# A change to a kernel

A Trainium2 kernel in raw Bass. Each change is traced through the code before it is run; then its result is given, and at the end why.

## The inputs

From the reference program:

~~~python
D_MODEL = 2048
BATCH = 1
SEQ = 512
DEPTH = 2
GRID_W = 64
CTX_LEN = 256
D_MIX = D_MODEL
D_CONV = D_MIX // 4
D_ATTN = D_MIX // 2
D_POOL = D_MIX // 4
N_HEADS = 8
V_DIM = D_ATTN // N_HEADS
QK_DIM = V_DIM // 2
ATTN_SCALE = QK_DIM ** -0.5
Q_BLOCK = 128
CONV_W = 3
POOL_WINDOWS = (2, 4, 8, 16)
N_POOL_GROUPS = 4
POOL_GROUP = D_POOL // N_POOL_GROUPS
ROPE_THETA = 10000.0
LN_EPS = 1e-5
RMS_EPS = 1e-5
DEEPNORM_ALPHA = (2 * DEPTH) ** 0.25
DEEPNORM_BETA = (8 * DEPTH) ** -0.25
SPLIT_SIZES = (D_CONV, D_CONV, D_CONV, D_CONV, D_ATTN, D_ATTN, D_ATTN, D_ATTN, D_POOL, D_POOL)
SPLIT_POINTS = tuple(int(s) for s in np.cumsum(SPLIT_SIZES)[:-1])
D_IN = sum(SPLIT_SIZES)
ATT_K_OFF = 4 * D_CONV + D_ATTN
ATT_V_END = 4 * D_CONV + 3 * D_ATTN
DEPTH_2 = 1
D_MIX_2 = D_MODEL
HEAD_DIM = 64
D_ATTN_2 = D_MIX_2 // 2
D_CONV_2 = D_MIX_2 - D_ATTN_2
N_Q_HEADS = D_ATTN_2 // HEAD_DIM
N_KV_HEADS = 4
GQA_GROUP = N_Q_HEADS // N_KV_HEADS
D_KV = N_KV_HEADS * HEAD_DIM
def setup_inputs(seed=0):
    out = dict(first_inputs(seed))
    for name, value in second_inputs(seed + 1).items():
        if name != "x":
            out[name + "_2"] = value
    return out
def setup_inputs(seed=0):
    import zlib
    import numpy as np
    out = dict(_drawn_inputs(seed))
    spreads = {}
    factors = {'ctx': 4.619,
     'b_mod': 6.473,
     'lam_q1': 8.0,
     'lam_k1': 8.0,
     'lam_q2': 8.0,
     'lam_k2': 8.0,
     'subln_g': 52.34,
     'pool_scale': 58.128,
     'sinks_2': 21.111,
     'rel_bias_2': 3.016}
    for name, (base, spread) in spreads.items():
        noise = np.random.default_rng([zlib.crc32(name.encode()), seed]).standard_normal(out[name].shape)
        drawn = base * np.exp(spread * noise) if base else spread * noise
        out[name] = __import__('jax').numpy.asarray(drawn.astype(out[name].dtype))
    for name, factor in factors.items():
        out[name] = (out[name] * factor).astype(out[name].dtype)
    return out
~~~

## The kernel

This version passes the check below. Parts that the changes do not touch are left out, as marked.

~~~python
import math
from contextlib import ExitStack
import numpy as np
import concourse.bass as bass
from concourse import mybir
F32 = mybir.dt.float32
F32R = mybir.dt.float32r
BF16 = mybir.dt.bfloat16
ALU = mybir.AluOpType
ACT = mybir.ActivationFunctionType
AX_X = mybir.AxisListType.X
P = 128
D = 2048
KT = D // P
SEQ, CTX = 512, 256
# ... lines 16 to 18 left out
PAD = max(WINDOWS) // 2
# ... lines 20 to 24 left out
BLOCK = 128
NEG = -3.0e38
MC = 512
MOD_KT = 2
MOD_TILES = KT // MOD_KT
MOD_COLS = MC // P
# ... lines 31 to 57 left out
M0_SLOTS = 4
# ... lines 59 to 69 left out
MOD_PARTS = 2 * MOD_TILES
MOD_LAYER = (0, 0, 1, 1, 2)
FIRST_OUT = {"c": [*range(11), 12, 13, 14, 11, 15], "a": [*range(11), 12, 13, 14, 15, 11]}
class At:
    def __init__(self, c, k=0, i=0):
        if isinstance(i, int):
            c, k, i = c + k * i, 0, 0
        self.c, self.k, self.i = c, k, i
    def __add__(self, n):
        return At(self.c + n, self.k, self.i)
    def __sub__(self, n):
        return self + -n
    @property
    def odd(self):
        assert self.k % 2 == 0
        return self.c % 2
    @property
    def half(self):
        assert self.k % 2 == 0
        return At(self.c // 2, self.k // 2, self.i)
    def times(self, n):
        return At(self.c * n, self.k * n, self.i)
    @property
    def val(self):
        return self.i * self.k + self.c if self.k else self.c
def build(nc, A, out):
    with ExitStack() as ctx:
        def sb(name, cols, dt=F32, rows=P):
# ... lines 98 to 101 left out
        def sem(name, credit=0):
            s = ctx.enter_context(nc.semaphore(name))
            credits[id(s)] = credit
            return s
# ... lines 106 to 112 left out
        xy = sb("xy", KT * SEQ)
# ... lines 114 to 117 left out
        ev = [sb(f"ev{n}", SEQ) for n in range(4)]
        evt = sb("evt", SEQ)
        work = sb("work", 4608)
        qb = sb("qb", SEQ)
        kb = sb("kb", CTX + 384)
        with nc.sbuf_tensor("c_ctx_row", [P, D], F32) as c_ctx_row:
# ... lines 124 to 129 left out
        modc = sb("modc", 5 * 48)
        csil = sb("csil", 48)
        ident = sb("ident", P)
        ones = sb("ones", P)
        edge = sb("edge", 4 * 16)
        lam = sb("lam", 2 * 8)
        sink = sb("sink", 16)
        small = sb("small", 32)
        msum = sb("msum", 2 * MOD_PARTS)
# ... lines 139 to 141 left out
        S = psum("S", 2048)
# ... lines 143 to 147 left out
        bias_row = kb[0:16, CTX:CTX + 384]
        mslot = (mraw[:, 0:MOD_KT * MC], mraw[:, MOD_KT * MC:])
        csil0 = rope[:, 0:KT * 32]
        mod0_sums, mod0_cols = misc, pv
        x_quarters = tuple(t.rearrange("p (k t) -> p k t", t=SEQ) for t in (gates[:, 0:4 * SEQ], c_ctx_row[:, 0:4 * SEQ]))
# ... lines 153 to 165 left out
        TOKENS = (slice(0, SEQ // 2), slice(SEQ // 2, SEQ))
# ... lines 167 to 180 left out
        y_pool_d = dram("y_pool_d", (P, 4, SEQ))
        m0_landed = [sem(f"m0_landed{n}") for n in range(4)]
        m0_used = sem("m0_used")
        m0_row = sem("m0_row")
# ... lines 185 to 191 stand in the diff
        u_evac = sem("u_evac")
        y_pre = sem("y_pre")
        y_pool_st = sem("y_pool_st")
        y_pool_ld = sem("y_pool_ld")
# ... lines 196 to 215 left out
        consts = sem("consts")
        rope_land = sem("rope_land")
        late_consts = sem("late_consts")
        setup_act = sem("setup_act")
        setup_dve = sem("setup_dve")
        setup_pe = sem("setup_pe")
# ... lines 222 to 291 left out
        def shown(s, n):
            n = (n if isinstance(n, At) else At(n)) + credits[id(s)]
            assert n.c > 0 or n.k, "a wait for nothing"
            return n.val
        def grant(eng, *sems):
            for s in sems:
                eng.sem_inc(s, credits[id(s)])
        def vec(name, c=0, n=1):
            a = VEC_AT[name]
            return vecs[:, bass.ds(c + a, n)]
# ... lines 302 to 318 left out
        UPPER = KT * CTX
# ... lines 320 to 323 left out
        def early_place(q):
            at = UPPER * (q % 2)
# ... lines 326 to 372 left out
        def _(sp):
            def load(j, src):
                sp.wait_ge(lo_done, shown(lo_done, (j - 1).times(2)))
                sp.dma_start(raw[:, j.odd * D:(j.odd + 1) * D], src).then_inc(raw_landed[j.odd], 16)
            def stream(phase, w, t0):
# ... lines 378 to 380 left out
                        load(j_at(phase, i, p), w[bass.ds(i * tiles + (t0 + p), 1)])
                if n_iter == 1:
                    body(0)
# ... lines 384 to 404 stand in the diff
                s = e % M0_SLOTS
                if e >= M0_SLOTS:
                    sp.wait_ge(m0_used, shown(m0_used, e - M0_SLOTS + 1))
                sp.dma_start(xy[:, s * D:(s + 1) * D], A["wm0"][e:e + 1]).then_inc(m0_landed[s], 16)
# ... lines 409 to 412 left out
            loop(sp, 1, N_CONV, cconv)
# ... lines 414 to 423 left out
            at = 0
# ... lines 425 to 429 left out
            for h, first, last, done, n in ((0, 0, 8, x_ready, x_at + 8), (0, 8, KT, pool_out, KT - POOL_FIRST),
# ... lines 431 to 434 left out
                sp.wait_ge(done, shown(done, n))
                if done is pool_out:
                    sp.wait_ge(x_ready, shown(x_ready, x_at + POOL_FIRST))
                sp.dma_start(out[:, first:last, TOKENS[h]], xy3[:, first:last, TOKENS[h]]).then_inc(out_st, 16)
            sp.wait_ge(out_st, shown(out_st, 6 * 16))
        @block.gpsimd
        def _(pool):
            def mods(phase, i, tiles=range(MOD_TILES), per=MOD_TILES):
                sets, col = MOD_OF[phase]
                first = (3 * D // MC * MOD_LAYER[sets[0]] + col // MOD_COLS - 2 * D // MC) * MOD_TILES
                for t in tiles:
                    m = At(CHUNK0[phase] * MOD_TILES + t, per, i)
                    pool.wait_ge(mod_used, shown(mod_used, m - 1))
                    pool.sem_inc(pool_step, 1)
                    pool.dma_start(mraw[:, m.odd * MOD_KT * MC:(m.odd + 1) * MOD_KT * MC],
                                   A["wm"][bass.ds(i * per + (first + t), 1)]).then_inc(mraw_landed[m.odd], 16)
            def store_bias(n):
                pool.dma_start(bias_d[2 * n * P * 384:2 * (n + 1) * P * 384].rearrange("(h q n) -> h q n", q=P, n=384),
                               bias_row[2 * n:2 * (n + 1), :].unsqueeze(1).broadcast_to([2, P, 384])).then_inc(bias_st, 16)
            def head_step(c):
                def load_v(i, waits=True):
                    l = PASS[c] - 1
                    if waits:
                        pool.wait_ge(pv_done, shown(pv_done, At(8 * PASS[c], 1, i)))
                        pool.sem_inc(pool_step, 1)
                    pool.dma_start(vtok[:, SEQ:SEQ + CTX], v_ctx[l][bass.ds(i, 1)]).then_inc(v_ld, 16)
                def step(i, attn=True, attn2=True):
                    if c == "c":
                        mods("chead", i, range(MOD_TILES // 4), MOD_TILES // 4)
                    else:
                        mods(c + "head", i, range(2))
                        if attn:
                            pool.wait_ge(qk_ready, shown(qk_ready, At(8 * PASS[c], 1, i)))
                            pool.sem_inc(pool_step, 1)
                        pool.dma_start(k_raw, k_ctx[PASS[c] - 1][bass.ds(i, 1)]).then_inc(k_ld, 16)
                        mods(c + "head", i, range(2, MOD_TILES))
                    if c == "c":
                        pool.wait_ge(qk_ready, shown(qk_ready, At(1, 1, i)))
                        pool.sem_inc(pool_step, 1)
                        pool.dma_start(k_ctx[0][bass.ds(i, 1)], kb[:, 0:CTX]).then_inc(k_st, 16)
                        pool.wait_ge(vt_evac, shown(vt_evac, At(1, 1, i)))
                        pool.sem_inc(pool_step, 1)
                        pool.dma_start(v_ctx[0][bass.ds(i, 1)], vtok[:, 0:CTX]).then_inc(v_st, 16)
                        return
                    if attn:
                        load_v(i - 1, waits=attn2)
# ... lines 481 to 487 stand in the diff
                    load_v(N_HEADS - 1)
                    for n in range(N_HEADS - 2, N_HEADS):
                        store_bias(n)
# ... lines 491 to 494 left out
            def pool_weights(l):
                pool.dma_start(work[:, POOLW:POOLW + 512], A["pool_w"][l]).then_inc(pool_w_land, 16)
            def residual(c, phase, x):
                T = TOK.get(c, SEQ)
                def body(i, begun=False):
                    for p in range(4):
# ... lines 501 to 507 left out
                        pool.sem_inc(pool_step, 1)
                        pool.dma_start((qb, kb)[p % 2][:, 0:T],
                                       x[:, bass.ds(i * 4 + p, 1), :]).then_inc(xin_land[p % 2], 16)
                        if phase == "cout":
                            k = i * 4 + p
                            if k < KT // 2:
                                pool.dma_start(early_x(k), A["xT"][:, k]).then_inc(early_x_land, 16)
                            else:
                                pool.dma_start(late_x(k), A["xT"][:, k]).then_inc(x_land, 16)
# ... lines 517 to 519 left out
                elif phase == "aout":
# ... lines 521 to 523 left out
                    loop(pool, 0, 4, body)
            def store(c, dst, count):
                pool.wait_ge(x_ready, shown(x_ready, count))
                pool.dma_start(dst, xy3 if c != "c" else xy[:, KT * CTX:].rearrange("p (k t) -> p k t", t=CTX))\
                    .then_inc(x_st, 16)
            grant(pool, rest_done)
            pool.dma_start(vecs[:], A["vecs"]).then_inc(vecs_land, 16)
            for dst, src in ((ident[:], A["ident"]), (ev[2][:], A["lam"].partition_broadcast(P)),
                             (sink[:], A["sinks"].partition_broadcast(P)),
                             (ev[3][0:32, 0:16], A["rel_bias"]), (ev[3][0:32, 16:400], A["onehot"]),
                             (bias_row[:], A["negmask"])):
                pool.dma_start(dst, src).then_inc(consts, 16)
            pool.dma_start(edge[:], A["edge"]).then_inc(late_consts, 16)
            def c_row(v):
                for h in range(2):
                    row = csil_d[v:v + 1, P // 2 * h:P // 2 * (h + 1), :].rearrange("o p k -> (o p k)")
                    pool.dma_start(c_rows[v][h], row.partition_broadcast(P)).then_inc(c_land, 16)
            pool.wait_ge(setup_dve, shown(setup_dve, 1))
# ... lines 542 to 550 left out
            pool.dma_start(rope, A["rope"]).then_inc(rope_land, 16)
# ... lines 552 to 571 left out
            pool.dma_start(work[:, 0:KT * CTX].rearrange("p (k t) -> p k t", t=CTX), c1_d).then_inc(x_land, 16)
            pool.wait_ge(bias_st, shown(bias_st, 16 * N_HEADS))
            residual("a", "aout", A["xT"])
            def kv1_store(i):
                pool.wait_ge(acc_free, shown(acc_free, a_at("kv1", i, 1) + 1))
                pool.sem_inc(pool_step, 1)
                pool.dma_start(k_ctx[1][bass.ds(i, 1)], kb[:, 0:CTX]).then_inc(k_st, 16)
                pool.wait_ge(vt_evac, shown(vt_evac, At(VT0["kv1"] + 1, 1, i)))
                pool.sem_inc(pool_step, 1)
# ... lines 581 to 602 left out
            def biases(i):
                pool.wait_ge(b_used, shown(b_used, At(0, 1, i)))
                pool.sem_inc(pool_step, 1)
                for e in range(2):
                    rows = bass.AP(bias_d.tensor, i * (2 * P * 384) + (e * P * 384 + BLOCK - 1), [[383, P], [1, 256]])
                    pool.dma_start(ev[1][:, 256 * e:256 * e + 256], rows).then_inc(b_ld, 16)
# ... lines 609 to 625 left out
        def _(act):
            def f(out, in_, func=ACT.Copy, **kw):
                return nc.scalar.activation(out, in_, func, **kw)
# ... lines 629 to 643 left out
            def modulate_pair(c, src, T, scale, bias, i, normed=None, to=whole):
                for s in range(2):
# ... lines 646 to 651 left out
                    f(inputs(c, h_hi, k), src(k), ACT.Identity, scale=scale(k), bias=bias(k)).then_inc(hhi_done, 1)
# ... lines 653 to 922 left out
            def inverse_deviation(c, to=t2):
# ... lines 924 to 926 left out
                f(to[:], t2[:], ACT.Exp, scale=-0.5).then_inc(ln_sd, 1)
            def squares_to_add(c, T, g, base=0):
                to = norm_buffers(c)[3]
                act.wait_ge(sq_added, shown(sq_added, At(D_AT[c], 4, g)))
                for n in range(4):
                    act.wait_ge(d_ready, shown(d_ready, At(D_AT[c] + n + 1, 4, g)))
                    f(to[n][:, 0:T], part(c, base + g * 4 + n, T), ACT.Square).then_inc(sq_ready, 1)
            def deviation(c, T, count):
# ... lines 935 to 939 left out
                f(var[:, 0:T], var[:, 0:T], ACT.Exp, scale=-0.5).then_inc(ln_sd, 1)
            def norm_affine(c, T, layer, first=0, last=KT):
                def body(i):
                    act.wait_ge(n_ready, shown(n_ready, At(LN_AT[c] + 1, 1, i)))
                    f(part(c, i, T), part(c, i, T), ACT.Identity, scale=vec(f"ln_g{layer}", i),
                      bias=vec(f"ln_b{layer}", i)).then_inc(x_ready, 1)
                loop(act, first, last, body)
# ... lines 947 to 978 stand in the diff
            mod0_row(2)
            hi(At(2))
            early_high(2)
            mod0_row(3)
            hi(At(3))
            mod0_row(4)
            early_high(3)
            mod0_row(5)
            hi(j_at("cconv", 0, 0))
            context_quarter(0)
            mod0_row(6)
            context_quarter(1)
            act.wait_ge(u_ctx_ready, shown(u_ctx_ready, 1))
            act.wait_ge(m0_used, shown(m0_used, M0_STEPS - M0_SLOTS + 1))
# ... lines 993 to 1000 left out
            for g in range(4):
                f(u_padded(True)[:, g, PAD:PAD + SEQ], S[:, SEQ * g:SEQ * (g + 1)]).then_inc(u_evac, 1)
# ... lines 1003 to 1066 left out
            def first_taps(c, done):
                act.wait_ge(conv_done, shown(conv_done, done + CONV0["glu"]))
                f(tile(xy, c + 8, SEQ), work[:, 0:SEQ], ACT.Identity, scale=vec("dw", c * TAPS), bias=vec("dw_b", c))
                f(t2[:], work[:, 1:1 + SEQ], scale=vec("dw", c * TAPS + 1)).then_inc(taps_begun, 1)
# ... lines 1071 to 1129 left out
            def attn2(i, proj=True, attn=True, silu=False, gate=True):
                for p in range(2):
# ... lines 1132 to 1154 left out
                    if attn and p == 1:
                        for e in range(2):
                            act.wait_ge(t2_done, shown(t2_done, At(e - 1, 2, i)))
                            f(s2[e][:, P:1024], S[:, 1024 * e + P:1024 * (e + 1)]).then_inc(t2_evac, 1)
# ... lines 1159 to 1174 left out
            def pw(i):
                for t in range(2):
                    j = j_at("pw", i, t)
                    hi(j + 1)
                    for s in range(2):
# ... lines 1180 to 1187 left out
                        f(ev[s][:], acc[a.odd][:, :], ACT.Identity,
                          bias=vec("b_pw", i * 4 + m)).then_inc(acc_free, 1)
                for s in range(4):
                    f(tile(h_hi, i * 4 + s, SEQ), tile(xy, i * 4 + s, SEQ)).then_inc(hhi_done, 1)
# ... lines 1192 to 1197 left out
            for k in (6, 7):
                act.wait_ge(old_ready, shown(old_ready, 8 * ST_NO["g"] + k + 1))
                act.wait_ge(ssq_added, shown(ssq_added, 16 * ST_NO["g"] + k + 3))
                f(ev[(k + 6) % 4][:], tile(xy, k, SEQ), ACT.Square).then_inc(ssq_ready, 1)
            def new_square(h, m):
# ... lines 1203 to 1205 left out
                f(ev[n % 4][:, TOKENS[h]], tile(xy, 14 + m, SEQ)[:, TOKENS[h]], ACT.Square).then_inc(ssq_ready, 1)
            def last_inverse(h):
# ... lines 1208 to 1212 left out
                f(last_dev[h], t2[:, TOKENS[h]], ACT.Exp, scale=-0.5).then_inc(ln_sd, 1)
            def last_affine(h, first, last):
                for k in range(first, last):
                    x = tile(xy, k, SEQ)[:, TOKENS[h]]
                    act.wait_ge(n_ready, shown(n_ready, LN_AT["g"] + KT * h + k + 1))
                    f(x, x, ACT.Identity, scale=vec("ln_g2", k), bias=vec("ln_b2", k)).then_inc(x_ready, 1)
# ... lines 1219 to 1227 left out
        def _(pe):
            mm = nc.tensor.matmul
# ... lines 1230 to 1246 left out
            UPPER_FIRST = [*range(KT // 2, KT), *range(KT // 2)]
            def weight_tile(j, a, T, h, first=False, beside=None, at=0, beside_n=3, ks=range(KT)):
                pe.wait_ge(acc_free, shown(acc_free, a - 1))
                product(acc[a.odd][:, 0:T], j, ks, split_before=h if first else None,
                        beside=beside, at=at, beside_n=beside_n).then_inc(tile_done, 1)
# ... lines 1252 to 1271 left out
                        pair_block(o, j_at("cconv", 0, 0), H_AT["c.h"], t, k)
            def early_block(q, t, n, of_x):
                j = At(q)
                if n == 0 and t % 2 == 0:
# ... lines 1276 to 1281 stand in the diff
                begins, ends = (q, n) == (0, 0), (q, n) == (3, 3)
                if not of_x:
                    begins = begins and t % 2 == 0
                mm(o, w_hi[:, w], h_hi[:, x], start=begins, stop=False, skip_group_check=not of_x)
                mm(o, w_hi[:, w], h_lo[:, x], start=False, stop=False, skip_group_check=not of_x)
                last = mm(o, w_lo[:, w], h_hi[:, x], start=False, stop=ends, skip_group_check=not of_x)
                if n == 3 and of_x == (q == 3) and t == 1:
                    last.then_inc(half_done, 1)
                if n == 3 and of_x == (q == 3) and t == 3:
                    last.then_inc(tile_done, 1)
                if ends and not of_x and t == 3:
                    last.then_inc(u_ctx_ready, 1)
            def first_pair(j, a, T, h, at=0, beside=None):
# ... lines 1295 to 1297 left out
                def block(t, k):
                    pair_block(o, j, h, t, k, at)
# ... lines 1300 to 1304 left out
                        if beside is not None:
                            beside()
                    if k >= lag:
                        block(1, k - lag)
# ... lines 1309 to 1328 stand in the diff
                pe.wait_ge(box_ready, shown(box_ready, n + 1))
                if n == 0:
                    pe.wait_ge(pool_w_land, shown(pool_w_land, 16))
                    pe.wait_ge(u_evac, shown(u_evac, 6))
# ... lines 1333 to 1336 left out
                mm(early_mix[:, 0:T], work[:, POOLW + P * g:POOLW + P * (g + 1)], early_d[:, 0:T],
# ... lines 1338 to 1360 left out
            def heads(c):
# ... lines 1362 to 1408 left out
                def mean_squares(i, osq):
                    pe.wait_ge(osq_done, shown(osq_done, At(h0, 1, i)))
                    mm(misc[:, 0:T], ones[:], osq[:, 0:T], start=True, stop=True).then_inc(ms_done, 1)
                def ctx_step(i, attn=True, norm=True):
                    for p in range(4):
                        early = isinstance(i, int) and i < 4 and p == 3
# ... lines 1415 to 1445 left out
                def step(i, proj=True, attn=True, norm=True, norm2=True):
# ... lines 1447 to 1461 left out
                    for p in range(4):
                        at, n = (phase, i) if proj else (c + "pool", 0)
# ... lines 1464 to 1502 left out
            def project_out(c, phase, last_head=None):
                T = TOK.get(c, SEQ)
                def first_tile():
                    j, a = j_at(phase, 0, 0), a_at(phase, 0, 0)
                    at, o = UPPER if c == "c" else 0, acc[a.odd][:, 0:T]
# ... lines 1508 to 1523 left out
                def body(i, beside=None, beside_n=3, last=False, tiles=range(4)):
                    for p in tiles:
                        weight_tile(j_at(phase, i, p), a_at(phase, i, p), T, H_AT[c + ".y"], p == 0,
                                    beside=beside if p == 0 else None, at=UPPER if c == "c" else 0, beside_n=beside_n,
                                    ks=UPPER_FIRST if c in "ca" and last and p == 3 else range(KT))
# ... lines 1529 to 1560 left out
            def last_deviation_sums(h):
                pe.wait_ge(dsum_ready, shown(dsum_ready, ST_NO["g"] + h + 1))
                mm(last_sums[h][0], ones[:], t1[:, TOKENS[h]], start=True, stop=True).then_inc(stat_done, 1)
                pe.wait_ge(ssum_ready, shown(ssum_ready, ST_NO["g"] + h + 1))
                mm(last_sums[h][1], ones[:], ssq[:, TOKENS[h]], start=True, stop=True).then_inc(stat_done, 1)
            def deviation_sums(c):
                pe.wait_ge(dsum_ready, shown(dsum_ready, ST_NO[c] + 1))
                mm(stats[0], ones[:], t1[:], start=True, stop=True).then_inc(stat_done, 1)
                pe.wait_ge(ssum_ready, shown(ssum_ready, ST_NO[c] + 1))
                mm(stats[1], ones[:], ssq, start=True, stop=True).then_inc(stat_done, 1)
            def mean(c, T):
                pe.wait_ge(rsum_ready, shown(rsum_ready, LN_NO[c] + 1))
                mm(pv[:, 0:T], ones[:], t1[:, 0:T], start=True, stop=True).then_inc(mean_done, 1)
            def added_squares_sum(c, T):
                _, squares, bank, _ = norm_buffers(c)
                pe.wait_ge(sqsum_ready, shown(sqsum_ready, SQ_AT[c] + 1))
                mm(bank[:, 0:T], ones[:], squares[:, 0:T], start=True, stop=True).then_inc(sq_used, 1)
            grant(pe, half_done, tile_done, s_ready, t_done, pv_done, vt_done, sq_used, pv2_done)
# ... lines 1579 to 1596 stand in the diff
                        early_block(*b)
                    at = to
            for b in early[at:]:
                early_block(*b)
            mod0_transposes(M0_GROUPS - 1)
# ... lines 1602 to 1718 left out
        def _(dve):
            tt, ts, stt = nc.vector.tensor_tensor, nc.vector.tensor_scalar, nc.vector.scalar_tensor_tensor
            phases_done = [0]
            def phase_done(name):
                dve.drain()
                dve.sem_inc(dve_phase, 1)
                assert DVE_PHASES[phases_done[0]] == name, name
                phases_done[0] += 1
            def lo(j, halves=(0, 1)):
                for h in halves:
                    dve.wait_ge(hi_done, shown(hi_done, j.times(2) + (h + 1)))
                    s = slice(j.odd * D + h * D // 2, j.odd * D + (h + 1) * D // 2)
                    tt(w_lo[:, s], raw[:, s], w_hi[:, s].bitcast(F32), ALU.subtract).then_inc(lo_done, 1)
# ... lines 1732 to 1757 left out
            def mod_tiles(phase, i, tiles):
                sets, _ = MOD_OF[phase]
                for t in tiles:
# ... lines 1761 to 1767 left out
                    def add(v, q, n, to):
                        at = MOD_PARTS * v + t * D // 2 // n + q
# ... lines 1770 to 2024 left out
            def early_pool(n):
                if n:
# ... lines 2027 to 2029 left out
                    to = u_padded(True)[:, g, PAD:PAD + SEQ] if is_x else part("c", 12 + g, CTX)
# ... lines 2031 to 2051 left out
            def box_means(box, d, T, g):
# ... lines 2053 to 2056 left out
                src, n, dst = 0, 1, 1
                while n < w:
# ... lines 2059 to 2061 left out
                    src, n, dst = dst, 2 * n, (2 if dst == 1 else 1)
# ... lines 2063 to 2097 left out
            def project_out(c, phase, alpha, which=None):
# ... lines 2099 to 2155 left out
                def last_tiles():
# ... lines 2157 to 2164 left out
                    def evacuated(h, m):
                        a, cols = a_at(phase, 3, 2 + m), TOKENS[h]
# ... lines 2167 to 2171 left out
                    def squares(h):
                        dve.drain()
                        dve.sem_inc(dsum_ready, 1)
# ... lines 2175 to 2177 left out
                        dve.sem_inc(ssum_ready, 1)
                    def variance(h):
                        cols = TOKENS[h]
# ... lines 2181 to 2183 left out
                        dve.sem_inc(last_rest_ready, 1)
# ... lines 2185 to 2211 left out
                    for k in range(DVE_LAST, KT):
                        x = part(c, k)[:, TOKENS[1]]
                        ts(x, x, vec("ln_g2", k), vec("ln_b2", k), ALU.mult, ALU.add).then_inc(dve_out, 1)
                if c == "c":
# ... lines 2216 to 2218 left out
                    dve.sem_inc(rsum_ready, 1)
                else:
# ... lines 2221 to 2226 left out
                    dve.sem_inc(rsum_ready, 1)
# ... lines 2228 to 2234 left out
                    dve.sem_inc(dsum_ready, 1)
# ... lines 2236 to 2239 left out
                    dve.sem_inc(ssum_ready, 1)
                phase_done(phase)
            def finish_stats(c):
# ... lines 2243 to 2248 left out
                stt(t2[:], stats[1], 1.0 / D, t2[:], ALU.mult, ALU.subtract).then_inc(dev_ready, 1)
# ... lines 2250 to 2285 left out
            nc.vector.memset(csil0, 0.0)
# ... lines 2287 to 2289 left out
            dve.wait_ge(setup_act, shown(setup_act, 1))
            stt(t2[:, 0:48], t1[:, 0:48], 1.0, vec("c0", 0, 48), ALU.add, ALU.mult)
            dve.drain()
            ts(csil[:], t2[:, 0:48], 0.5, None, ALU.mult)
            ts(csil0.rearrange("p (k n) -> p n k", n=32)[:, 0:2, :],
               t2[:, 0:2 * KT].rearrange("p (n k) -> p n k", n=2), 0.5, None, ALU.mult)
            dve.drain()
# ... lines 2297 to 2303 stand in the diff
                dve.drain()
                for w in range(2):
                    to = modc[:, 48 * w + 16 * what + 4 * Q:48 * w + 16 * what + 4 * (Q + 1)]
                    stt(to, part_sums.rearrange("p (s w) -> p w s", w=2)[:, w, :], float(what),
# ... lines 2308 to 2316 stand in the diff
                        last = stt(h_lo[:, to], x, mod(m, 1, k), h_hi[:, to].bitcast(F32), ALU.mult, ALU.subtract)
                    last.then_inc(e_lo, 1)
# ... lines 2319 to 2330 stand in the diff
                s = vec(f"subln{l}")
                ts(s, s, 1.0 - LAM_INIT[l], None, ALU.mult)
            dve.drain()
            for l in range(DEPTH):
                ts(lam[:, l:l + 1], lam[:, l:l + 1], -LAM_INIT[l], None, ALU.add)
# ... lines 2336 to 2348 stand in the diff
            lo(At(2))
            early_low(2)
            mod0_add(3)
            lo(At(3))
            mod0_add(4)
            early_low(3)
            mod0_add(5)
            lo(j_at("cconv", 0, 0))
            context_quarter(0)
            mod0_add(6)
# ... lines 2359 to 2368 left out
            for c, l in (("c", 0), ("a", 0), ("b", 1)):
# ... lines 2370 to 2413 left out
                if c == "b":
# ... lines 2415 to 2417 left out
                    dve.sem_inc(rest_ready, 1)
                    dve.wait_ge(stat_done, shown(stat_done, 2 * ST_NO["b"] + 2))
                    dve.wait_ge(mean_sq, shown(mean_sq, 1))
                    stt(t2[:], stats[1], 1.0 / D, t2[:], ALU.mult, ALU.subtract).then_inc(dev_ready, 1)
# ... lines 2422 to 2459 left out
            def glu(i, first=False):
                for ch in range(2):
# ... lines 2462 to 2466 left out
                    stt(work[:, TAPS - 1:TAPS - 1 + SEQ], evt[:], 1.0, ev[0][:], ALU.add, ALU.mult).then_inc(conv_done, 1)
# ... lines 2468 to 2488 left out
            def conv_silu(i):
                for s in range(2):
                    dve.wait_ge(th_done, shown(th_done, At(s - 1, 2, i)))
                    u = tile(xy, i * 2 + (6 + s), SEQ)
                    stt(u, ev[2 * s][:], 1.0, u, ALU.add, ALU.mult).then_inc(u2_ready, 1)
            def gate2(i):
                dve.wait_ge(acc_free, shown(acc_free, a_at("attn2", i, 1) + 1))
                stt(tile(xy, i, SEQ), evt[:], 1.0, ev[3][:], ALU.add, ALU.mult).then_inc(gate_used, 1)
            def attn2(i, proj=True, attn=True, silu=False, gate=True):
                B = ev[1][:, :].rearrange("p (e k) -> p e k", e=2)
                for p in range(2):
# ... lines 2500 to 2503 left out
                    if attn and p == 0:
                        dve.wait_ge(b_ld, shown(b_ld, At(0, 32, i)))
                        dve.wait_ge(pv2_done, shown(pv2_done, At(-1, 1, i)))
                        for e in range(2):
# ... lines 2508 to 2514 left out
                            if e == 1:
                                dve.sem_inc(b_used, 1)
# ... lines 2517 to 2571 left out
def rope_tables():
# ... lines 2573 to 2575 left out
    rows, cols = (t // 64).astype(np.float32), (t % 64).astype(np.float32)
# ... lines 2577 to 2581 left out
def edge_table():
    T = 64
    out = np.zeros((4, 16), np.float32)
    for g, w in enumerate(WINDOWS):
        for e in range(16):
            t = e if e < 8 else T - 16 + e
            lo, hi = max(t - w // 2, 0), min(t + w - w // 2, T)
# ... lines 2589 to 2601 left out
def kernel(x, c, ctx, c_ctx, w_mod, b_mod, w_in, conv_w, lam_q1, lam_k1, lam_q2, lam_k2, subln_g,
# ... lines 2603 to 2606 left out
    def cols(a):
        return np.asarray(a).reshape(-1, P).T
    def tiles(w):
        w = np.asarray(w)
        k, n = w.shape
        return w.reshape(k // P, P, n // P, P).transpose(2, 1, 0, 3).reshape(n // P, P, k)
    def tokens(a):
        return np.ascontiguousarray(np.asarray(a)[0].T.reshape(KT, P, -1).transpose(1, 0, 2))
    def by_group(t, pool=(0, 1)):
        order = [g + 4 * p for g in range(4) for p in (0, 2, 1, 3)]
# ... lines 2617 to 2622 stand in the diff
        w = np.asarray(w)
        w = w.reshape(KT, P, -1).transpose(2, 1, 0).reshape(-1, MOD_COLS, P, 2, D // 2)
        return w.transpose(0, 1, 3, 2, 4).reshape(-1, P, D // 2)
    heads2 = [4 * (2 * pair + e) + g for pair in range(2) for g in range(4) for e in range(2)]
    head_cols = np.concatenate([np.arange(64 * h, 64 * h + 64) for h in heads2])
    w2 = np.asarray(w_in_2)[0]
# ... lines 2629 to 2631 left out
    weave = lambda *a: np.stack(a, axis=1).reshape(-1, P, D)
    pw = tiles(np.asarray(w_pw_2)[0]).reshape(4, 2, P, D // 2).transpose(0, 2, 1, 3).reshape(4, P, D)
# ... lines 2634 to 2639 left out
    vec = {"b_mod0": cols(b_mod[0]), "b_mod1": cols(b_mod[1]), "b_mod2": cols(b_ada_2),
# ... lines 2641 to 2643 left out
           "ln_g0": cols(ln_g[0]), "ln_g1": cols(ln_g[1]), "ln_g2": cols(ln_g_2),
           "ln_b0": cols(ln_b[0]), "ln_b1": cols(ln_b[1]), "ln_b2": cols(ln_b_2),
           "dw": np.asarray(conv_w_2)[0].reshape(TAPS, 8, P).transpose(2, 1, 0).reshape(P, 8 * TAPS),
           "dw_b": cols(conv_b_2), "cln_g": cols(conv_ln_g_2), "cln_b": cols(conv_ln_b_2), "b_pw": cols(b_pw_2),
           "c0": cols(c), "c1": cols(c_ctx), "c2": cols(c_2)}
    onehot, bar = distance_tables()
    wo0 = tiles(w_out[0])
    wo0[-1] = np.roll(wo0[-1], D // 2, axis=1)
    arrays = {
        "w0": np.concatenate([by_group(tiles(w_in[0]), (1,)), wo0]),
# ... lines 2654 to 2660 stand in the diff
        "vecs": np.concatenate([vec[n] for n, _ in VECS], axis=1),
        "lam": np.stack([lams[2 * a + s][l] for l in range(DEPTH) for a in range(2) for s in range(2)]).reshape(512),
        "sinks": np.asarray(sinks_2)[0][heads2],
        "rel_bias": np.asarray(rel_bias_2)[:, heads2],
        "pool_w": np.asarray(pool_w).transpose(0, 2, 1, 3).reshape(DEPTH, P, 512),
        "ident": np.eye(P, dtype=np.float32), "rope": rope_tables(), "edge": edge_table(),
# ... lines 2667 to 2676 left out
~~~

## The check

Each version is built for the chip and then run in the instruction-level simulator with its race detector on. The run must end, and the outputs must be finite and agree with the reference within bounds. A version can fail by a data race, a semaphore race, a deadlock, NaN or inf, wrong values, a read of memory that it has not written, or a refusal by the build. The simulator fills memory that was never written with NaN and refuses most reads of bytes that still belong to an earlier tile.

## Change 1, to the kernel above

~~~diff
--- before.py
+++ after.py
@@ -185,7 +185,8 @@
         m0_cols = sem("m0_cols")
         m0_sum = sem("m0_sum")
         m0_mod = sem("m0_mod")
-        x0_landed = [sem(f"x0_landed{n}") for n in range(2)]
+        bias_made = sem("bias_made")
+        x0_landed = [sem(f"x0_landed{n}") for n in range(3)]
         e_hi = sem("e_hi")
         e_lo = sem("e_lo")
         u_ctx_ready = sem("u_ctx_ready")
@@ -384,21 +385,23 @@
                 else:
                     loop(sp, 0, n_iter, body)
             w0, w1, w2 = A["w0"], A["w1"], A["w2"]
-            def load_x(q):
+            def load_x(q, first=0, last=4):
                 if q >= 2:
                     sp.wait_ge(e_lo, shown(e_lo, 4 * (q - 1)))
-                sp.dma_start(x_quarters[q % 2], A["xT"][:, 4 * q:4 * (q + 1)]).then_inc(x0_landed[q % 2], 16)
-                sp.dma_start(work[:, 4 * q * CTX:4 * (q + 1) * CTX].rearrange("p (k t) -> p k t", t=CTX),
-                             A["ctxT"][:, 4 * q:4 * (q + 1)]).then_inc(x0_landed[q % 2], 16)
-            EARLY_LOADS = {0: 0, 7: 1, 12: 2, 17: 3}
-            EARLY_X = {4: 0, 8: 1, 13: 2, 18: 3}
+                ks = slice(4 * q + first, 4 * q + last)
+                landed = x0_landed[2 if last == 2 else q % 2]
+                sp.dma_start(x_quarters[q % 2][:, first:last], A["xT"][:, ks]).then_inc(landed, 16)
+                sp.dma_start(work[:, ks.start * CTX:ks.stop * CTX].rearrange("p (k t) -> p k t", t=CTX),
+                             A["ctxT"][:, ks]).then_inc(landed, 16)
+            EARLY_LOADS = {2: 0, 7: 1, 12: 2, 17: 3}
+            EARLY_X = {2: (0, 0, 2), 4: (0, 2, 4), 8: (1,), 13: (2,), 18: (3,)}
             FIRST_LOADS = {25: 0, 29: 1}
             for e in range(M0_STEPS):
                 if e in EARLY_LOADS:
                     q = EARLY_LOADS[e]
                     load(At(q), A["wp0"][q:q + 1])
                 if e in EARLY_X:
-                    load_x(EARLY_X[e])
+                    load_x(*EARLY_X[e])
                 if e in FIRST_LOADS:
                     p = FIRST_LOADS[e]
                     load(j_at("cconv", 0, p), w0[p:p + 1])
@@ -481,7 +484,7 @@
                 step(0, attn=False)
                 step(1, attn2=False)
                 if c == "a":
-                    pool.wait_ge(setup_dve, shown(setup_dve, 3))
+                    pool.wait_ge(bias_made, shown(bias_made, 1))
                     for i in range(2, N_HEADS):
                         step(i)
                         store_bias(i - 2)
@@ -947,32 +950,38 @@
             grant(act, acc_free, exp_done, at_evac, var_ready, vt_evac, t2_evac)
             act.wait_ge(vecs_land, shown(vecs_land, 16))
             f(t1[:, 0:48], vec("c0", 0, 48), ACT.Tanh, scale=0.5).then_inc(setup_act, 1)
-            act.wait_ge(setup_dve, shown(setup_dve, 2))
-            f(small[:, 4:8], small[:, 0:4], ACT.Exp).then_inc(setup_act, 1)
             def mod0_row(g):
                 act.wait_ge(m0_used, shown(m0_used, 4 * (g + 1)))
                 if g >= 2:
-                    act.wait_ge(m0_cols, shown(m0_cols, g - 1))
+                    act.wait_ge(m0_cols, shown(m0_cols, g))
                 f(ev[g % 2][:], mod0_sums[:, :]).then_inc(m0_row, 1)
-            def early_high(q):
-                act.wait_ge(m0_mod, shown(m0_mod, q + 1))
-                act.wait_ge(x0_landed[q % 2], shown(x0_landed[q % 2], 32 * (q // 2 + 1)))
+            def mod0_half_row(h):
+                act.wait_ge(m0_used, shown(m0_used, 2 * (h + 1)))
+                f(ev[0][:, MC // 2 * h:MC // 2 * (h + 1)], mod0_sums[:, MC // 2 * h:MC // 2 * (h + 1)]).then_inc(m0_row, 1)
+            def early_high(q, first=0, last=4):
+                act.wait_ge(m0_mod, shown(m0_mod, q + 2 if q else last // 2))
+                landed = x0_landed[2 if last == 2 else q % 2]
+                act.wait_ge(landed, shown(landed, 32 * (q // 2 + 1)))
                 if q >= 2:
                     act.wait_ge(tile_done, shown(tile_done, q - 1))
                 x_place, ctx_place = early_place(q)
-                for n in range(4):
+                for n in range(first, last):
                     k = 4 * q + n
                     f(h_hi[:, x_place(n)], x_quarters[q % 2][:, n, :], scale=mod(0, 1, k)).then_inc(e_hi, 1)
                     f(h_hi[:, ctx_place(n)], ctx_tile(k), scale=mod(1, 1, k)).then_inc(e_hi, 1)
             def context_quarter(q):
-                act.wait_ge(m0_mod, shown(m0_mod, 5 + q))
+                act.wait_ge(m0_mod, shown(m0_mod, 6 + q))
                 if q == 0:
                     act.wait_ge(tile_done, shown(tile_done, 3))
                 for i in range(2 * q, 2 * q + 2):
                     modulate_pair("c.h", ctx_tile, CTX, *by_set(1), i)
+            mod0_half_row(0)
             hi(At(0))
-            mod0_row(0)
-            early_high(0)
+            early_high(0, 0, 2)
+            mod0_half_row(1)
+            early_high(0, 2, 4)
+            act.wait_ge(setup_dve, shown(setup_dve, 2))
+            f(small[:, 4:8], small[:, 0:4], ACT.Exp).then_inc(setup_act, 1)
             mod0_row(1)
             hi(At(1))
             early_high(1)
@@ -1276,6 +1285,8 @@
                     pe.wait_ge(lo_done, shown(lo_done, j.times(2) + (1 + t // 2)))
                 if t == 0:
                     pe.wait_ge(e_lo, shown(e_lo, 4 * q + n + 1))
+                if (q, t, n, of_x) == (0, 3, 0, True):
+                    pe.wait_ge(bias_made, shown(bias_made, 1))
                 w = slice(j.odd * D + (4 * t + n) * P, j.odd * D + (4 * t + n + 1) * P)
                 x = early_place(q)[0 if of_x else 1](n)
                 o = S[:, SEQ * t:SEQ * (t + 1)] if of_x else acc[t // 2][:, CTX * (t % 2):CTX * (t % 2 + 1)]
@@ -1309,20 +1320,30 @@
             def mod0_step(e, slot):
                 g, part_k = e // 4, e % 4
                 pe.wait_ge(m0_landed[slot], shown(m0_landed[slot], 16 * (e // M0_SLOTS + 1)))
-                if g >= 1 and part_k == 0:
-                    pe.wait_ge(m0_row, shown(m0_row, g))
+                if g == 0:
+                    h, part_k = e // 2, e % 2
+                    to = mod0_sums[:, MC // 2 * h:MC // 2 * (h + 1)]
+                    for q in range(8):
+                        k, rows = 8 * part_k + q, slice(32 * (q % 4), 32 * (q % 4 + 1))
+                        last = mm(to[rows, :], csil0[:, 32 * k:32 * (k + 1)],
+                                  xy[:, slot * D + MC // 2 * q:slot * D + MC // 2 * (q + 1)],
+                                  start=part_k == 0 and q < 4, stop=part_k == 1 and q >= 4)
+                    last.then_inc(m0_used, 1)
+                    return
+                if part_k == 0:
+                    pe.wait_ge(m0_row, shown(m0_row, g + 1))
                 to = mod0_sums
                 for q in range(4):
                     k = 4 * part_k + q
                     last = mm(to[32 * q:32 * (q + 1), :], csil0[:, 32 * k:32 * (k + 1)],
                               xy[:, slot * D + MC * q:slot * D + MC * (q + 1)], start=part_k == 0, stop=part_k == 3)
                 last.then_inc(m0_used, 1)
-            def mod0_transposes(g):
+            def mod0_transposes(g, cols=range(MOD_COLS)):
                 to, row = mod0_cols, ev[g % 2]
-                pe.wait_ge(m0_row, shown(m0_row, g + 1))
+                pe.wait_ge(m0_row, shown(m0_row, g + 2 if g else cols.stop // 2))
                 if g >= 1:
-                    pe.wait_ge(m0_sum, shown(m0_sum, g))
-                for s in range(MOD_COLS):
+                    pe.wait_ge(m0_sum, shown(m0_sum, g + 1))
+                for s in cols:
                     last = nc.tensor.transpose(to[:, P * s:P * (s + 1)], row[:, P * s:P * (s + 1)], ident[:])
                 last.then_inc(m0_cols, 1)
             def early_product(n):
@@ -1579,18 +1600,20 @@
             pe.wait_ge(setup_dve, shown(setup_dve, 1))
             early = [(q, t, n, of_x) for q in range(3) for t in range(4) for n in range(4) for of_x in (True, False)]
             early += [(3, t, n, of_x) for of_x in (False, True) for t in range(4) for n in range(4)]
-            FIRST_EARLY, KEPT = 4, 5
+            early[0:32] = [(0, t, n, of_x) for first in (0, 2) for t in range(4) for n in (first, first + 1) for of_x in (True, False)]
+            FIRST_EARLY, KEPT = 2, 5
             at = 0
             for e in range(M0_STEPS):
-                if e and e % 4 == 0:
-                    mod0_transposes(e // 4 - 1)
-                mod0_step(e, e % M0_SLOTS)
-                if e == 1:
+                if e == 2:
+                    mod0_transposes(0, range(0, 2))
                     pe.wait_ge(consts, shown(consts, 6 * 16))
                     mm(S[0:16, 3 * SEQ:3 * SEQ + 384], ev[3][0:32, 0:16], ev[3][0:32, 16:400], start=True, stop=True)\
                         .then_inc(setup_pe, 1)
-                if e == FIRST_EARLY:
-                    pe.wait_ge(setup_dve, shown(setup_dve, 3))
+                if e == 4:
+                    mod0_transposes(0, range(2, 4))
+                elif e and e % 4 == 0:
+                    mod0_transposes(e // 4 - 1)
+                mod0_step(e, e % M0_SLOTS)
                 if e >= FIRST_EARLY:
                     to = (len(early) - KEPT) * (e - FIRST_EARLY + 1) // (M0_STEPS - FIRST_EARLY)
                     for b in early[at:to]:
@@ -2297,7 +2320,7 @@
             dve.sem_inc(setup_dve, 1)
             def mod0_add(g):
                 Q, what, part_sums = g % 4, 1 - g // 4, msum[:, 8 * (g % 2):8 * (g % 2 + 1)]
-                dve.wait_ge(m0_cols, shown(m0_cols, g + 1))
+                dve.wait_ge(m0_cols, shown(m0_cols, g + 2))
                 nc.vector.tensor_reduce(part_sums.rearrange("p (s w) -> p s w", w=2),
                                         mod0_cols[:, :].rearrange("p (s q n) -> p s n q", s=4, q=4)[:, :, 0:2, :],
                                         AX_X, ALU.add).then_inc(m0_sum, 1)
@@ -2308,9 +2331,23 @@
                         vec("b_mod0", 16 * what + 4 * Q, 4), ALU.add, ALU.add)
                 dve.drain()
                 dve.sem_inc(m0_mod, 1)
-            def early_low(q):
+            def mod0_half_add(h):
+                part_sums = msum[:, 4 * h:4 * (h + 1)]
+                dve.wait_ge(m0_cols, shown(m0_cols, h + 1))
+                nc.vector.tensor_reduce(part_sums.rearrange("p (s w) -> p s w", w=2),
+                                        mod0_cols[:, MC // 2 * h:MC // 2 * (h + 1)]
+                                        .rearrange("p (s q n) -> p s n q", s=2, q=4)[:, :, 0:2, :],
+                                        AX_X, ALU.add).then_inc(m0_sum, 1)
+                dve.drain()
+                for w in range(2):
+                    at = 48 * w + 16 + 2 * h
+                    stt(modc[:, at:at + 2], part_sums.rearrange("p (s w) -> p w s", w=2)[:, w, :], 1.0,
+                        vec("b_mod0", 16 + 2 * h, 2), ALU.add, ALU.add)
+                dve.drain()
+                dve.sem_inc(m0_mod, 1)
+            def early_low(q, first=0, last=4):
                 x_place, ctx_place = early_place(q)
-                for n in range(4):
+                for n in range(first, last):
                     k = 4 * q + n
                     for m, (to, x) in enumerate(((x_place(n), x_quarters[q % 2][:, n, :]), (ctx_place(n), ctx_tile(k)))):
                         dve.wait_ge(e_hi, shown(e_hi, 8 * q + 2 * n + m + 1))
@@ -2319,12 +2356,20 @@
             def context_quarter(q):
                 for i in range(2 * q, 2 * q + 2):
                     modulate_pair("c.h", ctx_tile, CTX, *by_set(1), i)
+            mod0_half_add(0)
+            lo(At(0))
+            early_low(0, 0, 2)
+            dve.wait_ge(setup_pe, shown(setup_pe, 1))
+            tt(bias_row[:], bias_row[:], S[0:16, 3 * SEQ:3 * SEQ + 384], ALU.add).then_inc(bias_made, 1)
+            mod0_half_add(1)
+            early_low(0, 2, 4)
             dve.wait_ge(consts, shown(consts, 6 * 16))
             pairs = ev[2][:, :].rearrange("p (a s d) -> p a s d", s=2, d=QK)
             t1p = t1[:, 0:256].rearrange("p (a d) -> p a d", d=QK)
             tt(t1p, pairs[:, :, 0, :], pairs[:, :, 1, :], ALU.mult)
             dve.drain()
             nc.vector.tensor_reduce(small[:, 0:4], t1p, AX_X, ALU.add).then_inc(setup_dve, 1)
+            mod0_add(1)
             dve.wait_ge(setup_act, shown(setup_act, 2))
             for l in range(DEPTH):
                 tt(lam[:, l:l + 1], small[:, 5 + 2 * l:6 + 2 * l], small[:, 4 + 2 * l:5 + 2 * l], ALU.subtract)
@@ -2336,13 +2381,7 @@
             for name in ("cln_g", "cln_b"):
                 s = vec(name, 0, 8)
                 ts(s, s, 0.5, None, ALU.mult)
-            dve.wait_ge(setup_pe, shown(setup_pe, 1))
-            tt(bias_row[:], bias_row[:], S[0:16, 3 * SEQ:3 * SEQ + 384], ALU.add).then_inc(setup_dve, 1)
-            lo(At(0))
             dve.wait_ge(late_consts, shown(late_consts, 16))
-            mod0_add(0)
-            early_low(0)
-            mod0_add(1)
             lo(At(1))
             early_low(1)
             mod0_add(2)
@@ -2617,6 +2656,8 @@
         order += [16 + h + 8 * p for h in range(8) for p in range(4)]
         order += [48 + g + 4 * p for g in range(4) for p in pool]
         return t[order]
+    def first_columns(w):
+        return w.reshape(2, 8, P, 3, 4, 2, MC // 2)[:, :, :, 1, 0].transpose(3, 0, 2, 1, 4).reshape(4, P, D)
     def by_quarter(t):
         return t.reshape(4, P, 4, D // 4).transpose(2, 1, 0, 3).reshape(4, P, D)
     def mod_weight(w):
@@ -2654,7 +2695,9 @@
         "wp0": by_quarter(tiles(w_in[0])[48:52]),
         "w1": np.concatenate([by_group(tiles(w_in[1])), tiles(w_out[1])]),
         "w2": np.concatenate([weave(ga, gb, gc), tiles(k2), tiles(v2), weave(q2, g2), pw, tiles(wo2)]),
-        "wm0": np.asarray(w_mod)[0].reshape(4, 4, P, 3, 4, MC)[:, :, :, 1::-1].transpose(3, 4, 0, 2, 1, 5).reshape(2 * KT, P, D),
+        "wm0": np.concatenate([first_columns(np.asarray(w_mod)[0]),
+                               np.asarray(w_mod)[0].reshape(4, 4, P, 3, 4, MC)[:, :, :, 1::-1].transpose(3, 4, 0, 2, 1, 5)
+                               .reshape(2 * KT, P, D)[4:]]),
         "wm": np.concatenate([mod_weight(np.asarray(w_mod)[0][:, 2 * D:]), mod_weight(w_mod[1]),
                               mod_weight(np.asarray(w_ada_2)[0])]),
         "xT": tokens(x), "ctxT": tokens(ctx),
~~~

### Trace

1. Hunks in order.
 - Semaphores: `bias_made` is new; `x0_landed` grows from 2 to 3.
 - SP: `load_x` takes a sub-range of a quarter; `EARLY_LOADS` moves tile 0 to e=2; `EARLY_X` splits quarter 0 between e=2 and e=4.
 - Pool: the bias store waits on `bias_made` in place of `setup_dve` 3.
 - ACT: `mod0_half_row` is added; counts on `m0_cols` and `m0_mod` shift by one; the Exp moves after quarter 0.
 - PE: `early_block` waits on `bias_made` before S bank 3; `mod0_step` has a group-0 form; transposes go by halves; the q=0 blocks are reordered; `FIRST_EARLY` becomes 2; the bias product moves from e=1 to e=2.
 - DVE: `mod0_half_add` is added, `early_low` takes a range, and the bias add and lambda work are reordered.
 - Host: `first_columns` feeds `wm0` rows 0 to 3.

2. Host layout. `reshape(2, 8, P, 3, 4, 2, MC // 2)` has axes part, q, p, which, Q, h, c. Index `[1, 0]` selects which=1, Q=0, the columns old group 0 held (`1::-1` puts which=1 first). `transpose(3, 0, 2, 1, 4)` gives h, part, p, q, c, so tile e = 2h + part and column 256q + c. PE reads `h, part_k = e // 2, e % 2`, k = 8·part_k + q, and `slot * D + MC // 2 * q`. Rows k·128 + p agree, and 8·256 = 2048 = D. The remaining rows `[4:]` are unchanged.

3. Group-0 product. Each half writes [32, 256] in four quadrants; q = 0..3 of the first part start, q = 4..7 accumulate, and the second part accumulates and stops. The h=1 start clears bits over the whole bank in each quadrant. The Trainium skill on PSUM says `first_mm` clears bits and not data, and half 0 receives no further sums, so its values are safe.

4. Does PE write `mod0_sums` for h=1 (e=2) while ACT reads half 0? They share a bank. `mod0_transposes(0, range(0, 2))` comes first at e=2 and waits `m0_row` for `cols.stop // 2` = 1, which `mod0_half_row(0)` posts on completion. Group 1 at e=4 waits `m0_row` g+1 = 2. Both are closed by those waits.

5. Does the second transpose pair (e=4) write `mod0_cols` while DVE reduces the first half? For g=0 there is no `m0_sum` wait. It waits `m0_row` ≥ 2, posted by `mod0_half_row(1)`. On ACT that follows `early_high(0, 0, 2)`, which waits `m0_mod` ≥ 1; DVE posts this after the reduce and `dve.drain()`. The order therefore runs DVE → ACT → PE and the same-bank access is ordered indirectly.

6. Shifted counts.
 - `m0_cols` is 1, 2 for the halves, then g+2. `mod0_row(2)` waits 2, which frees `ev[0]`; `mod0_row(3)` waits 3, after transposes of group 1.
 - `m0_sum`: transposes g wait g+1; g=1 waits 2, both half reduces; g=7 waits 8, add(6).
 - `m0_row`: row g posts g+2 and transposes g wait g+2.
 - `m0_mod`: half adds post 1, 2; add(g) posts g+2. `early_high(1)` waits 3, `early_high(3)` waits 5, and `context_quarter(0)` waits 6, which is add(4).
 - `m0_used` remains one per step.

7. Half add values. The rearrange s=2, q=4, n=32 covers 256 columns, takes vectors 0:2 and sums four quadrants into [P, 2, 2] at `msum[:, 4h:4h+4]`. `modc` columns 48w+16+2h and bias 16+2h match the old Q=0, what=1 formula. Drains sit between reduce, add and post.

8. Loads. `load_x(0, 0, 2)` posts 32 on `x0_landed[2]`; `early_high(0, 0, 2)` selects the same one by `last == 2` and waits 32. `load_x(0, 2, 4)` posts 32 on index 0, and q=2 waits 64 there; its DMAs are issued only after `e_lo` ≥ 4, hence after the first 32 was consumed. Index 1 is unaffected. The sum 32 is the full count of both copies, so no partial increment satisfies it.

9. Reordered blocks. There are 2·4·2·2 = 32 entries, so the list stays at 128. At e=2, 123·1//30 = 4 blocks: t=0, n=0,1, both streams. e=3 takes t=1, e=4 t=2, e=5 t=3, e=6 starts n=2. The t=0 entries wait `e_lo` 1, 2 and later 3, 4 before other t use them. Starts stay first: `acc[0]` starts at t=0, n=0 before t=1, n=0 overwrites cleared bits; `acc[1]` starts at t=2. `half_done` fires at n=3, t=1, after all t=0,1 blocks; `tile_done` at n=3, t=3 is last. e=31 reaches 123 and the five kept follow.

10. S bank 3. The bias product at e=2 writes S[0:16, 1536:1920]; DVE waits `setup_pe` and posts `bias_made`. The first block in that bank, (0, 3, 0, True), precedes its False partner and waits `bias_made`. The removed `setup_dve` 3 wait guarded this use. The DVE add now runs before its own `consts` wait; PE's `consts` 96 wait before the product, followed by `setup_pe`, orders the loaded `bias_row` indirectly. One operand is in PSUM, which is legal. `store_bias` waits `bias_made`, so the count removed from `setup_dve` is replaced at both printed places.

11. Could the earlier early blocks deadlock?
 - PE e=2 needs `e_lo` 2. That needs DVE `early_low(0, 0, 2)` after `lo(At(0))`, ACT `hi(At(0))` and `early_high`, and SP's e=2 loads, issued before any `m0_used` wait (first at e=4).
 - `m0_mod` 1 needs the first transposes, earlier at e=2.
 - `mod0_half_row(1)` needs `m0_used` 4, posted at e=3, whose t=1 blocks need no new data.
 - At e=4, SP issues `load_x(0, 2, 4)` before its `m0_used` wait; PE transposes then release `mod0_half_add(1)`. At e=5 `bias_made` precedes that add on DVE. At e=6 `e_lo` 3 needs only e=4 work.
 - e=8 needs row(1), which sits behind the ACT Exp. Exp needs `setup_dve` 2, posted after `early_low(0, 2, 4)` and `consts`. DVE then waits `m0_cols` 3 from e=8. q=1 blocks begin at e=9 or 10 and follow. The chain has no cycle.

12. Other hazards. Half rows write and transpose disjoint `ev[0]` columns. `modc` 18:20 is written while ACT reads 16:18, so bytes are disjoint. `msum[:, 0:8]` is reused only by add(2) on the same engine after drains. `setup_act` keeps 1 then 2. ACT and DVE lines left out might use an old `m0_mod` or `setup_dve` value; nothing printed shows one. Two added semaphores against the 256 on the core, of which some are reserved, cannot be totalled here.

13. Forecast: every printed wait matches a producer. The riskiest access is the second transpose pair into the bank DVE reduces, closed by `act.wait_ge(m0_mod, shown(m0_mod, q + 2 if q else last // 2))` ahead of `mod0_half_row(1)`. A pass is expected.

Verdict before the run: it passes the check (chance of passing: 84 in 100).

### Result

The version failed with a data race.

~~~text
RaceCondition: Single-core race (core 0)
READ(ident) without proper synchronization with prior op WRITE(ident) that updates consts to 16, but this READ only waited on consts >= 0. The prior op is SDMA packets on SWDGE queue 0 (qPoolDynamic) engines 0,1,2,3,4,5,6,7,8,9,10,11,12,13,14,15 (#1 on engine 0).
Prior Instruction I-877 :  PL DMACopy out=[dt.float32@ident_set:[[128, 128], [1, 128]]] in=[dt.float32@in_ident_set:[[128, 128], [1, 128]]] queue=qPoolDynamic mode=Copy oob_is_err=True cce_op=AluOpType.bypass single_packet=False ant_dge_precooked=False  update:S[consts]+=16
Current Instruction I-5810 :  PE Matmult wait:S[m0_row]>=1 out=[dt.float32@pv_set:[[512, 128], [1, 128]]] in=[dt.float32@ident_set:[[128, 128], [1, 128]], dt.float32@ev0_set:[[512, 128], [1, 128]]] start_tensor_calc=True stop_tensor_calc=True is_transpose=True tile_size=(128, 128) tile_position=(0, 0) 
~~~

## Trying a fix

The message names a PE transpose, I-5810, that reads `ident` and `ev0` after waiting `m0_row` >= 1. Its prior op is the Pool DMA that writes `ident` and raises `consts` to 16; the read has waited `consts` >= 0. At e=2 the change calls `mod0_transposes(0, range(0, 2))` one line before `pe.wait_ge(consts, shown(consts, 6 * 16))`. Previously that wait stood at e=1 and the first transposes at e=4, so it covered `ident`. The `m0_row` chain through ACT never waits `consts`. With all six copies on the one semaphore `consts`, the repair can put its full count of 96 before the first transpose; moving the existing line up does so and still guards the bias product. The transposes at e=4 and later follow it, and DVE's `bias_row` read stays ordered through `setup_pe`.

~~~diff
--- before.py
+++ after.py
@@ -1606,6 +1606,6 @@
             for e in range(M0_STEPS):
                 if e == 2:
+                    pe.wait_ge(consts, shown(consts, 6 * 16))
                     mod0_transposes(0, range(0, 2))
-                    pe.wait_ge(consts, shown(consts, 6 * 16))
                     mm(S[0:16, 3 * SEQ:3 * SEQ + 384], ev[3][0:32, 0:16], ev[3][0:32, 16:400], start=True, stop=True)\
                         .then_inc(setup_pe, 1)
~~~

PE now passes `consts` 96 before any read of `ident`, and program order carries that to every later transpose and to the bias product. The printed constant DMAs come before Pool's `setup_dve` wait and need nothing from the steps at e=2, so no cycle is added and no count changes. What remains is a second fault hidden by the first, such as the reordered DVE work meeting a left-out line; a pass is more likely. Chance of passing: 83 in 100.

The patched version passed the check.

The run confirms that `ident` was the only fault the check saw; the patched version was not run on a chip. The patch cures it, since 96 includes the `ident` copy's full increment. The first transposes now also wait for five copies they do not read. The later transposes share the same queue, so no other printed place needs mending, and the rest of the change stays.

## Why change 1 failed

The rule that decides the case is the Trainium skill's in "DMA: Bandwidth & Descriptors": only the completion semaphore's full count shows that a copy's data has landed. Before the change, PE's queue order protected these reads, because its wait for all the constants preceded every transpose. With the transposes moved ahead of that wait, a chip could transpose with a stale identity and get wrong columns; how often was not measured.

The trace in hindsight. What step 4 says of the bank is true, but it stopped short. It quoted `mod0_transposes(0, range(0, 2))` and asked only who frees the `mod0_sums` bank. It never listed the operands of `nc.tensor.transpose(to[:, P * s:P * (s + 1)], row[:, P * s:P * (s + 1)], ident[:])`, so nobody asked who writes the identity before the first, now earlier, read.

Step 10 did name "PE's `consts` 96 wait before the product", yet used it only for `bias_row`. Step 13's claim that every printed wait matches a producer leaves out reads that have no wait. Its choice of the second transpose pair as the riskiest access was wrong: that access is ordered, and the unordered one is the first pair's read of `ident`. The order could be seen in the printed diff: the patched version differs from the failing one only in which of two adjacent lines comes first.

A smaller slip is in step 12: `msum[:, 8 * (g % 2):8 * (g % 2 + 1)]` gives columns 0 to 7 to `mod0_add(4)` and `mod0_add(6)` as well as `mod0_add(2)`; all run on DVE with drains between them, so nothing changes.

To carry over. When a change moves an instruction ahead of a semaphore wait on the same engine, list every operand it reads, constants such as a transpose identity included, and find the wait, on that engine or through a chain from another, that orders each read after its writer at the new place.
